# A change to a kernel

A Trainium2 kernel in Tile for eight cores. Each change is traced through the code before it is run; then its result is given, and at the end why.

## The inputs

From the reference program:

~~~python
D_MODEL = 1024
BATCH = 1
SEQ = 512
DEPTH = 1
SB_HEADS = 16
SB_HEAD_DIM = 64
SB_WIDTH = SB_HEADS * SB_HEAD_DIM
CONV_CHANNELS = D_MODEL
CONV_WIDTH = 31
D_FF = 2816
Q_BLOCK = 128
N_SUBLAYERS = 3
N_MOD = 3
MACARON_WEIGHT = 0.5
DEEPNORM_ALPHA = (2.0 * DEPTH) ** 0.25
DEEPNORM_BETA = (8.0 * DEPTH) ** -0.25
LN_EPS = 1e-5
IN_SPLITS = (SB_WIDTH, SB_WIDTH, SB_WIDTH, CONV_CHANNELS, CONV_CHANNELS, D_MODEL, D_MODEL)
IN_WIDTH = sum(IN_SPLITS)
kernel_name = "hybrid_stickbreak_conformer_macaron_deepnorm_adaln"
_first_inputs = setup_float32
~~~

The reference program's inputs, by name, type and shape, before any split over the cores:

~~~text
x: bfloat16 [1, 512, 1024]
c: bfloat16 [1, 1024]
w_ada: bfloat16 [1, 1024, 9216]
b_ada: bfloat16 [1, 9216]
ffn1_w_gu: bfloat16 [1, 1024, 5632]
ffn1_w_down: bfloat16 [1, 2816, 1024]
ln1_g: bfloat16 [1, 1024]
ln1_b: bfloat16 [1, 1024]
w_in: bfloat16 [1, 1024, 7168]
w_sb_out: bfloat16 [1, 1024, 1024]
conv_w: bfloat16 [1, 31, 1024]
conv_b: bfloat16 [1, 1024]
conv_ln_g: bfloat16 [1, 1024]
conv_ln_b: bfloat16 [1, 1024]
w_conv_out: bfloat16 [1, 1024, 1024]
w_out: bfloat16 [1, 1024, 1024]
ln2_g: bfloat16 [1, 1024]
ln2_b: bfloat16 [1, 1024]
ffn2_w_gu: bfloat16 [1, 1024, 5632]
ffn2_w_down: bfloat16 [1, 2816, 1024]
ln3_g: bfloat16 [1, 1024]
ln3_b: bfloat16 [1, 1024]
~~~

## The kernel

This version passes the check below.

~~~python
from concourse import mybir
import concourse.bass as bass
F32 = mybir.dt.float32
BF = mybir.dt.bfloat16
I32 = mybir.dt.int32
ACT = mybir.ActivationFunctionType
ALU = mybir.AluOpType
RG = [list(range(8))]
ALPHA = 2.0 ** 0.25
EPS = 1e-5
C = 256
NC = 2
COLS8 = ("core_a", "core_b", "hbm")
MMB = 4
ATB = 4
def input_shard_spec():
    return {
        "c": (None, COLS8),
        "w_ada": (None, COLS8, None),
        "ffn1_w_down": (None, COLS8, None),
        "ffn2_w_down": (None, COLS8, None),
        "conv_w": (None, None, COLS8),
        "conv_b": (None, COLS8),
    }
def kernel(tc, ins, outs):
    nc = tc.nc
    out = outs[0]
    with (
        tc.sbuf_pool(name="wts", bufs=1) as wp,
        tc.sbuf_pool(name="big", bufs=1) as bp,
        tc.sbuf_pool(name="tmp", bufs=2) as tp,
        tc.psum_pool(name="ps", bufs=4) as pp,
    ):
        G(nc, tc, ins, out, wp, bp, tp, pp).run()
def advance(g, n=1):
    for _ in range(n):
        next(g, None)
def drain(g):
    for _ in g:
        pass
def weave(main, *sides):
    for i, _ in enumerate(main):
        for at, g, n in sides:
            if at == i:
                advance(g, n)
def mix(*turns):
    left = [[g, n] for g, n in turns]
    while any(n for _, n in left):
        for t in left:
            if t[1]:
                advance(t[0])
                t[1] -= 1
class G:
    def __init__(self, nc, tc, ins, out, wp, bp, tp, pp):
        self.nc, self.tc, self.ins, self.out = nc, tc, ins, out
        self.wp, self.bp, self.tp, self.pp = wp, bp, tp, pp
        self.trig = {}
    def mm(self, shape, dt=F32):
        return self.pp.tile(shape, dt, name="mm", tag="mm", bufs=MMB)
    def att(self, shape, dt=F32):
        return self.pp.tile(shape, dt, name="att", tag="att", bufs=ATB)
    def bc(self, ap2, n):
        return ap2.unsqueeze(2).to_broadcast([ap2.shape[0], ap2.shape[1], n])
    def run(self):
        tc, bp = self.tc, self.bp
        recv = {}
        def rt(name, shape, dt=BF):
            recv[name] = bp.tile(shape, dt, name=name)
        rt("mA", [128, 8, 16], F32)
        rt("mB", [128, 8, 24], F32)
        rt("mC", [128, 8, 32], F32)
        for c in range(NC):
            rt(f"rs{c}", [128, 2, 8, 128])
            rt(f"u2{c}", [128, 8, 8, 32])
            rt(f"ca{c}", [128, 8, 32])
            rt(f"gt{c}", [128, 8, 64])
            rt(f"at{c}", [128, 8, 32])
        bufs = [t[:] for t in recv.values()]
        recv = {n: t[:].rearrange("p r b t -> p r (b t)") if n[0] == "u" else t[:] for n, t in recv.items()}
        for c in range(NC):
            rs, u = recv.pop(f"rs{c}"), recv[f"u2{c}"]
            recv[f"u3{c}"] = u
            for h in range(2):
                recv[f"rs1{c}{h}"] = recv[f"rs2{c}{h}"] = rs[:, h]
                recv[f"o{c}{h}"] = u[64 * h : 64 * h + 64]
        names = list(recv)
        with tc.collective(replica_groups=RG, shared_outs=bufs, sems=len(names)) as cc:
            self.cc = cc
            self.recv = recv
            self.sem = dict(zip(names, cc.sems))
            E = mybir.EngineType
            with tc.manual_schedule(engines={E.PE, E.Activation, E.DVE, E.Pool, E.SP}):
                self.body()
    def send(self, name, src, pattern, a2a):
        dst = self.recv[name]
        kw = {"rearrange": pattern} if a2a else {"repeat": pattern}
        inc = self.cc.remote_dma_broadcast_einops(dst, src, remote_sem=self.sem[name], **kw)
        self.trig[name] = self.cc.last_trigger
        self.cc.wait_inc(self.sem[name], inc, acquire=[dst])
    def preload(self, f):
        t = self.tp.tile([128, 1], F32, name="pl", tag="pl")
        self.nc.scalar.activation(t[:], self.onesm[:, 0:1], f)
    def warm(self, n):
        ps = self.mm([128, 128])
        for _ in range(n):
            self.nc.tensor.matmul(ps[:], lhsT=self.ident[:], rhs=self.ident[:], start=True, stop=True)
    def behind(self, load, name):
        t = self.trig[name]
        t = getattr(t, "ins", t)
        self.tc.add_manual_dep(
            load.ins, t.name, mybir.DependencyInfo(mybir.DependencyClass.Sync, mybir.DependencyReason.DATA), reason="gate"
        )
    def consts(self):
        nc, bp = self.nc, self.bp
        self.ident = bp.tile([128, 128], BF, name="ident")
        nc.gpsimd.memset(self.ident[:], 1.0)
        nc.gpsimd.affine_select(
            out=self.ident[:], in_=self.ident[:], pattern=[[-1, 128]], compare_op=ALU.is_equal,
            fill=0.0, base=0, channel_multiplier=1,
        )
        self.nones = bp.tile([128, 128], BF, name="nones")
        nc.gpsimd.memset(self.nones[:], -1.0)
        self.hbuf = bp.tile([128, 30 + 512], BF, name="hbuf")
        nc.gpsimd.memset(self.hbuf[:, 0:30], 0.0)
        self.onesm = bp.tile([128, 128], BF, name="onesm")
        nc.gpsimd.memset(self.onesm[:], 1.0 / 1024.0)
        self.ntri = bp.tile([128, 128], BF, name="ntri")
        nc.gpsimd.affine_select(
            out=self.ntri[:], in_=self.nones[:], pattern=[[-1, 128]], compare_op=ALU.is_ge,
            fill=0.0, base=0, channel_multiplier=1,
        )
        self.negm = bp.tile([128, 128], BF, name="negm")
        nc.gpsimd.memset(self.negm[:], -1e30)
        nc.gpsimd.affine_select(
            out=self.negm[:], in_=self.negm[:], pattern=[[-1, 128]], compare_op=ALU.is_ge,
            fill=0.0, base=0, channel_multiplier=1,
        )
    def loads_first(self):
        nc, wp, bp, ins = self.nc, self.wp, self.bp, self.ins
        self.wada = wp.tile([128, 72, 128], BF, name="wada", tag="early1")
        self.wf = self.wada[:].rearrange("p a b -> p (a b)")
        nc.sync.dma_start(out=self.wf[:, 0:2048], in_=ins["w_ada"][0][:, 0:2048])
        self.cT = bp.tile([128, 1], BF, name="cT")
        nc.scalar.dma_start(out=self.cT[:], in_=ins["c"].rearrange("o p -> p o"))
        self.xu = wp.tile([128, 8192], BF, name="xu", tag="early2")
        self.x = self.xu[:, 0:4096].rearrange("p (b d) -> p b d", b=4)
        self.u1 = self.xu[:, 4096:8192].rearrange("p (b d) -> p b d", b=8)
        self.xr = ins["x"][0].rearrange("(b p) d -> p b d", p=128)
        nc.sync.dma_start(out=self.x[:, 0:2, :], in_=self.xr[:, 0:2, :])
        self.va = bp.tile([72, 128], BF, name="va")
        nc.scalar.dma_start(out=self.va[:], in_=ins["b_ada"][0].rearrange("(i f) -> i f", i=72))
        self.pid = nc.sync.partition_id()
        self.wgu, self.wd = {}, {}
        self.load_gu(1, 0)
        self.vcw = bp.tile([32, 128], BF, name="vcw")
        self.vln = bp.tile([64, 128], BF, name="vln")
    LNV = ["ln1_g", "ln1_b", "ln2_g", "ln2_b", "conv_ln_g", "conv_ln_b", "ln3_g", "ln3_b"]
    def load_vecs(self, eng, a, b):
        for n in range(a, b):
            eng.dma_start(
                out=self.vln[8 * n : 8 * n + 8, :], in_=self.ins[self.LNV[n]][0].rearrange("(k p) -> k p", p=128)
            )
    def load_gu(self, n, j):
        nc, pid = self.nc, self.pid
        if j == 0:
            self.wgu[n] = self.wp.tile([128, 8, 2, 352], BF, name=f"wgu{n}", tag="wgu")
        src = self.ins[f"ffn{n}_w_gu"][0].rearrange("(k p) (j f) -> p k j f", p=128, j=2)
        return nc.sync.dma_start(out=self.wgu[n][:, :, j, :], in_=src[:, :, j, bass.ds(pid * 352, 352)])
    def load_d(self, n):
        nc = self.nc
        w = self.wd[n] = self.wp.tile([128, 3, 1024], BF, name=f"wd{n}", tag="wd")
        src = self.ins[f"ffn{n}_w_down"][0]
        r = nc.sync.dma_start(out=w[:, 0:2, :], in_=src[0:256, :].rearrange("(k p) d -> p k d", p=128))
        nc.sync.dma_start(out=w[0:96, 2, :], in_=src[256:352, :])
        return r
    def load_ada(self, a, b):
        return self.nc.sync.dma_start(out=self.wf[:, 128 * a : 128 * b], in_=self.ins["w_ada"][0][:, 128 * a : 128 * b])
    def load_win(self, cols):
        src = self.ins["w_in"][0].rearrange("(k p) (i f) -> p k i f", p=128, i=7)
        o = self.pid * 128
        return [
            self.nc.sync.dma_start(out=self.win[:, :, i, :], in_=src[:, :, i, bass.ds(o, 128)]) for i in cols
        ]
    def load_sq(self, name, tag, half):
        if half == 0:
            self.wo[name] = self.wp.tile([128, 8, 1024], BF, name=name, tag=tag)
        w = self.wo[name]
        src = self.ins[name][0].rearrange("(k p) f -> p k f", p=128)
        r = [
            self.nc.sync.dma_start(out=w[:, k : k + 2, :], in_=src[:, k : k + 2, :])
            for k in range(4 * half, 4 * half + 4, 2)
        ]
        return r[0]
    def mods_part(self, name, i0, n):
        nc, bp = self.nc, self.bp
        ps = self.mm([128, n])
        for i in range(n):
            nc.tensor.matmul(ps[:, i : i + 1], lhsT=self.wada[:, i0 + i, :], rhs=self.scT[:], start=True, stop=True)
        part = bp.tile([128, n], F32, name="part" + name)
        nc.vector.tensor_copy(part[:], ps[:])
        self.send(name, part[:], "R p i -> S p R i", False)
    def mods_sum(self, name, i0, n):
        nc, bp = self.nc, self.bp
        red = bp.tile([128, n], F32, name="red" + name)
        nc.vector.tensor_reduce(
            out=red[:], in_=self.recv[name].rearrange("p r i -> p i r"), op=ALU.add, axis=mybir.AxisListType.X
        )
        mod = bp.tile([128, n // 8, 8], F32, name="mod" + name)
        nc.vector.tensor_tensor(
            out=mod[:].rearrange("p i f -> p (i f)"), in0=red[:], in1=self.bada[:, i0 : i0 + n], op=ALU.add
        )
        return mod
    def t8(self, name):
        return self.bp.tile([128, 8], F32, name=name)
    def vec(self, n):
        return self.vln_t[:, 8 * n : 8 * n + 8]
    def fold(self, nm, n, sh, sc):
        nc, t8, vec = self.nc, self.t8, self.vec
        g, b, s = t8(f"G{nm}"), t8(f"B{nm}"), t8(f"s{nm}")
        nc.vector.tensor_scalar(out=s[:], in0=sc, scalar1=1.0, scalar2=None, op0=ALU.add)
        nc.vector.tensor_tensor(out=g[:], in0=vec(n), in1=s[:], op=ALU.mult)
        nc.vector.tensor_tensor(out=b[:], in0=vec(n + 1), in1=s[:], op=ALU.mult)
        nc.vector.tensor_tensor(out=b[:], in0=b[:], in1=sh, op=ALU.add)
        ag, ab = t8(f"ag{nm}"), t8(f"ab{nm}")
        nc.vector.tensor_scalar(out=ag[:], in0=vec(n), scalar1=ALPHA, scalar2=None, op0=ALU.mult)
        nc.vector.tensor_scalar(out=ab[:], in0=vec(n + 1), scalar1=ALPHA, scalar2=None, op0=ALU.mult)
        return g[:], b[:], ag[:], ab[:]
    def scaled(self, name, ap, f):
        t = self.t8(name)
        self.nc.vector.tensor_scalar(out=t[:], in0=ap, scalar1=f, scalar2=None, op0=ALU.mult)
        return t[:]
    def xstage(self, c, evac):
        nc = self.nc
        pss = []
        for f2 in range(4):
            ps = self.att([128, 2, C], BF)
            for i in range(2):
                fb = 2 * f2 + i
                for b in range(2):
                    nc.tensor.transpose(
                        ps[:, i, 128 * b : 128 * b + 128], self.x[:, 2 * c + b, 128 * fb : 128 * fb + 128], self.ident[:]
                    )
            pss.append(ps)
            if c == 0:
                yield
        for f2, ps in enumerate(pss):
            for i in range(2):
                fb = 2 * f2 + i
                o = self.u1[:, fb, C * c : C * c + C]
                if evac[fb] == "D":
                    nc.vector.tensor_scalar(
                        out=o, in0=ps[:, i], scalar1=self.sc1p[:, fb : fb + 1], scalar2=self.sh1[:, fb : fb + 1],
                        op0=ALU.mult, op1=ALU.add,
                    )
                else:
                    nc.scalar.activation(
                        o, ps[:, i], ACT.Identity, bias=self.sh1[:, fb : fb + 1], scale=self.sc1p[:, fb : fb + 1]
                    )
            if c == 1:
                yield
    def xown(self):
        nc, bp = self.nc, self.bp
        ps = self.mm([128, 8, 64], BF)
        for fb in range(8):
            nc.tensor.transpose(ps[:, fb, :], self.xo[:, 128 * fb : 128 * fb + 128], self.ident[0:64, 0:64])
        self.xoT = bp.tile([128, 8, 64], BF, name="xoT")
        nc.scalar.copy(self.xoT[:], ps[:])
    def ffn(self, n, c, rhs, gs, evac):
        nc = self.nc
        wgu, wd = self.wgu[n], self.wd[n]
        hT = self.tp.tile([128, 3, C], BF, name=f"hT{n}", tag="hT")
        sas = []
        for j in range(2):
            for m in range(3):
                M = 128 if m < 2 else 96
                p = self.mm([128, C])
                for k in range(8):
                    nc.tensor.matmul(
                        p[:M, :], lhsT=wgu[:, k, j, 128 * m : 128 * m + M], rhs=rhs(k), start=(k == 0), stop=(k == 7)
                    )
                if j == 0:
                    sa = self.tp.tile([128, C], F32, name="sa", tag="sa", bufs=4)
                    nc.scalar.activation(sa[:M, :], p[:M, :], ACT.Silu)
                    sas.append(sa)
                else:
                    nc.vector.tensor_tensor(out=hT[:M, m, :], in0=sas[m][:M, :], in1=p[:M, :], op=ALU.mult)
                yield
        snd = self.tp.tile([128, 2, 8, 4, 32], BF, name="snd", tag="snd")
        for fb in range(8):
            ps = self.mm([128, C])
            for k in range(3):
                K = 128 if k < 2 else 96
                nc.tensor.matmul(
                    ps[:], lhsT=wd[:K, k, 128 * fb : 128 * fb + 128], rhs=hT[:K, k, :], start=(k == 0), stop=(k == 2)
                )
            pv = ps[:].rearrange("p (s t) -> p s t", t=32)
            g = gs()
            if evac[fb] == "A":
                nc.scalar.activation(snd[:, fb // 4, :, fb % 4, :], pv, ACT.Copy, scale=g[:, fb : fb + 1])
            else:
                nc.vector.tensor_scalar(
                    out=snd[:, fb // 4, :, fb % 4, :], in0=pv, scalar1=g[:, fb : fb + 1], scalar2=None, op0=ALU.mult
                )
            if fb % 4 == 3:
                h = fb // 4
                self.send(f"rs{n}{c}{h}", snd[:, h].rearrange("p s b t -> p s (b t)"), "R p S f -> S p R f", True)
            yield
    def pre_norm(self, n, c, add):
        nc, tp = self.nc, self.tp
        ps = self.mm([128, 8, 32])
        pre = tp.tile([128, 8, 32], F32, name="pre", tag="pre")
        pb = tp.tile([128, 2, 8, 32], BF, name="pb", tag="pb")
        for h in range(2):
            fb = slice(4 * h, 4 * h + 4)
            r = self.recv[f"rs{n}{c}{h}"]
            for k in range(8):
                nc.tensor.matmul(
                    ps[:, fb, :].rearrange("p b t -> p (b t)"), lhsT=self.ident[:], rhs=r[:, k, :],
                    start=(k == 0), stop=(k == 7),
                )
            add(fb, ps[:, fb], pre[:, fb])
            nc.scalar.activation(pb[:, 1, fb], pre[:, fb], ACT.Square)
            nc.vector.tensor_copy(pb[:, 0, fb], pre[:, fb])
            yield
        return pre, pb
    def norm(self, pre, pb, g, b, odt, root=False, halves=False):
        nc, tp = self.nc, self.tp
        st = self.mm([128, 2, 32])
        if pre.dtype == BF:
            for i, src in ((0, pre), (1, pb[:, 1])):
                for fb in range(8):
                    nc.tensor.matmul(st[:, i, :], lhsT=self.onesm[:], rhs=src[:, fb, :], start=(fb == 0), stop=(fb == 7))
        else:
            for fb in range(8):
                nc.tensor.matmul(st[:], lhsT=self.onesm[:], rhs=pb[:, :, fb, :], start=(fb == 0), stop=(fb == 7))
        V = nc.vector
        def sm(name):
            return tp.tile([128, 32], F32, name=name, tag=name)
        s = tp.tile([128, 2, 32], F32, name="st", tag="st")
        V.tensor_copy(s[:], st[:])
        yield
        m2, v, y, t = sm("m2"), sm("v"), sm("y"), sm("t")
        V.tensor_tensor(out=m2[:], in0=s[:, 0, :], in1=s[:, 0, :], op=ALU.mult)
        yield
        d = tp.tile([128, 8, 32], F32, name="d", tag="d")
        V.scalar_tensor_tensor(out=v[:], in0=s[:, 1, :], scalar=EPS, in1=m2[:], op0=ALU.add, op1=ALU.subtract)
        yield
        if not root:
            V.tensor_tensor(out=d[:], in0=pre[:], in1=s[:, 0, :].unsqueeze(1).to_broadcast([128, 8, 32]), op=ALU.subtract)
            yield
        V.tensor_scalar(out=v[:], in0=v[:], scalar1=EPS, scalar2=None, op0=ALU.max)
        yield
        dg = tp.tile([128, 8, 32], F32, name="dg", tag="dg")
        if root:
            nc.gpsimd.tensor_tensor(
                out=d[:], in0=pre[:], in1=s[:, 0, :].unsqueeze(1).to_broadcast([128, 8, 32]), op=ALU.subtract
            )
            nc.gpsimd.tensor_tensor(out=dg[:], in0=d[:], in1=self.bc(g, 32), op=ALU.mult)
            nc.scalar.activation(t[:], v[:], ACT.Sqrt)
            V.reciprocal(out=y[:], in_=t[:])
            yield
        else:
            V.tensor_scalar(
                out=y[:].bitcast(I32), in0=v[:].bitcast(I32), scalar1=-0.5, scalar2=float(0x5F3759DF),
                op0=ALU.mult, op1=ALU.add,
            )
            yield
            V.tensor_tensor(out=dg[:], in0=d[:], in1=self.bc(g, 32), op=ALU.mult)
            yield
            for _ in range(2):
                V.tensor_tensor(out=t[:], in0=y[:], in1=y[:], op=ALU.mult)
                yield
                V.scalar_tensor_tensor(out=t[:], in0=t[:], scalar=-0.5, in1=v[:], op0=ALU.mult, op1=ALU.mult)
                yield
                V.scalar_tensor_tensor(out=y[:], in0=t[:], scalar=1.5, in1=y[:], op0=ALU.add, op1=ALU.mult)
                yield
        rb = y[:].unsqueeze(1).to_broadcast([128, 8, 32])
        o = tp.tile([128, 8, 32], odt, name="no", tag="no" + str(odt))
        for fb in (slice(0, 4), slice(4, 8)) if halves else (slice(0, 8),):
            n = fb.stop - fb.start
            V.tensor_tensor(out=dg[:, fb], in0=dg[:, fb], in1=y[:].unsqueeze(1).to_broadcast([128, n, 32]), op=ALU.mult)
            if not halves:
                yield
            V.tensor_tensor(out=o[:, fb], in0=dg[:, fb], in1=self.bc(b[:, fb], 32), op=ALU.add)
        return o, d, rb
    def ln_resid(self, c, pre, pb, tabs, uname, store):
        nc, tp = self.nc, self.tp
        g, b, ag, ab = tabs
        u, d, rb = yield from self.norm(pre, pb, g, b, BF)
        self.send(f"{uname}{c}", u[:].rearrange("p b t -> p (b t)"), "R p f -> S p R f", False)
        yield
        ax = tp.tile([128, 8, 32], F32, name="ax" + uname, tag="ax" + uname)
        nc.gpsimd.tensor_tensor(out=ax[:], in0=d[:], in1=rb, op=ALU.mult)
        nc.gpsimd.tensor_tensor(out=ax[:], in0=ax[:], in1=self.bc(ag, 32), op=ALU.mult)
        nc.gpsimd.tensor_tensor(out=ax[:], in0=ax[:], in1=self.bc(ab, 32), op=ALU.add)
        store[c] = ax
    def ln1(self, c):
        def add(fb, ps, out):
            self.nc.vector.scalar_tensor_tensor(
                out=out, in0=self.xoT[:, fb, 32 * c : 32 * c + 32], scalar=ALPHA, in1=ps, op0=ALU.mult, op1=ALU.add
            )
        pre, pb = yield from self.pre_norm(1, c, add)
        yield from self.ln_resid(c, pre, pb, self.t2, "u2", self.ax1)
        yield
    def win_step(self, c, which):
        nc = self.nc
        u = self.recv[f"u2{c}"].rearrange("p r (b t) -> p r b t", t=32)
        cols = slice(C * c, C * c + C)
        for w in which:
            if w == "t":
                pvt = self.mm([128, 2, 128], BF)
                for tb in range(2):
                    nc.tensor.transpose(pvt[:, tb, :], vT[:, 128 * tb : 128 * tb + 128], self.ident[:])
                nc.vector.tensor_copy(self.vt[:, 2 * c : 2 * c + 2, :], pvt[:])
                continue
            ps = self.mm([128, C])
            i = "qkvabGH".index(w)
            for k in range(8):
                nc.tensor.matmul(ps[:], lhsT=self.win[:, k, i, :], rhs=u[:, :, k, :], start=(k == 0), stop=(k == 7))
            if w == "b":
                th = self.tp.tile([128, C], F32, name="th", tag="th")
                nc.scalar.activation(th[:], ps[:], ACT.Tanh, scale=0.5)
            elif w == "a":
                nc.vector.scalar_tensor_tensor(
                    out=self.hbuf[:, 30 + C * c : 30 + C * c + C], in0=th[:], scalar=1.0, in1=ps[:],
                    op0=ALU.add, op1=ALU.mult,
                )
            elif w == "q":
                nc.vector.tensor_scalar(
                    out=self.qT[:, cols], in0=ps[:], scalar1=0.125, scalar2=None, op0=ALU.mult
                )
            elif w == "k":
                nc.vector.tensor_copy(self.kT[:, cols], ps[:])
            elif w == "v":
                vT = self.tp.tile([128, C], BF, name="vT", tag="vT")
                nc.vector.tensor_copy(vT[:], ps[:])
            else:
                j = "GH".index(w)
                if j == 0:
                    gs = self.tp.tile([128, 8, 2, 32], BF, name="gs", tag="gs")
                nc.scalar.activation(gs[:, :, j, :], ps[:].rearrange("p (s t) -> p s t", t=32), ACT.Tanh, scale=0.5)
                if j == 1:
                    self.send(f"gt{c}", gs[:].rearrange("p s j t -> p (s j t)"), "R p (S f) -> S p R f", True)
            yield
    def taps(self, c, js):
        acc = self.acc[c] = self.tp.tile([128, C], F32, name="acc", tag="acc")
        for n, j in enumerate(js):
            h = self.hbuf[:, C * c + j : C * c + j + C]
            w = self.cw[:, j : j + 1]
            if n == 0:
                self.nc.gpsimd.tensor_scalar(out=acc[:], in0=h, scalar1=w, scalar2=0.5, op0=ALU.mult, op1=ALU.mult)
            else:
                t = self.tp.tile([128, C], F32, name="tap", tag="tap")
                self.nc.gpsimd.tensor_scalar(out=t[:], in0=h, scalar1=w, scalar2=0.5, op0=ALU.mult, op1=ALU.mult)
                self.nc.gpsimd.tensor_tensor(out=acc[:], in0=acc[:], in1=t[:], op=ALU.add)
            yield
    def conv(self, c, js):
        nc = self.nc
        ps = self.mm([128, C])
        for j in js:
            nc.tensor.matmul(
                ps[:], lhsT=self.diag[:, j, :], rhs=self.hbuf[:, C * c + j : C * c + j + C],
                start=(j == js[0]), stop=(j == js[-1]),
            )
            if j != js[-1]:
                yield
        cs = self.tp.tile([128, C], BF, name="cs", tag="cs")
        nc.vector.scalar_tensor_tensor(
            out=cs[:], in0=ps[:], scalar=self.convb, in1=self.acc[c][:], op0=ALU.add, op1=ALU.add
        )
        self.send(f"ca{c}", cs[:], "R p (S t) -> S p R t", True)
        yield
    def conv_ln(self, c):
        nc, tp = self.nc, self.tp
        pre = self.recv[f"ca{c}"]
        pb = tp.tile([128, 2, 8, 32], BF, name="pb", tag="pb")
        nc.scalar.activation(pb[:, 1], pre, ACT.Square)
        yield
        h, _, _ = yield from self.norm(pre, pb, self.hcg, self.hcb, F32)
        yield
        th = tp.tile([128, 8, 32], F32, name="cth", tag="cth")
        nc.scalar.activation(th[:], h[:], ACT.Tanh)
        yield
        s = tp.tile([128, 8, 32], BF, name="cslu", tag="cslu")
        nc.vector.scalar_tensor_tensor(out=s[:], in0=th[:], scalar=1.0, in1=h[:], op0=ALU.add, op1=ALU.mult)
        self.cs[c] = s
        yield
    def attention(self, c):
        nc, tp = self.nc, self.tp
        nj = 2 * (c + 1)
        t0 = C * c
        lo = [max(0, 128 * j - t0) for j in range(nj)]
        pairs = [list(range(b, b + 2)) for b in range(0, nj, 2)]
        zs, sbs, ws = {}, {}, {}
        def act(out, ps, pr, f):
            if 128 * pr[1] < t0:
                nc.scalar.activation(out[:], ps[:], f)
                return
            for n, j in enumerate(pr):
                nc.scalar.activation(out[:, n, lo[j] :], ps[:, n, lo[j] :], f)
        for h in range(2):
            hp = slice(64 * h, 64 * h + 64)
            for pr in pairs:
                ps = self.att([128, 2, C])
                for n, j in enumerate(pr):
                    nc.tensor.matmul(
                        ps[:, n, lo[j] :], lhsT=self.kT[hp, 128 * j : 128 * j + 128], rhs=self.qT[hp, t0 + lo[j] : t0 + C],
                        start=(n == 0), stop=True, skip_group_check=True,
                    )
                    if 128 * j >= t0:
                        nc.tensor.matmul(
                            ps[:, n, lo[j] : lo[j] + 128], lhsT=self.ident[:], rhs=self.negm[:],
                            start=False, stop=True, skip_group_check=True,
                        )
                sb = tp.tile([128, 2, C], BF, name="sb", tag="sb", bufs=4)
                act(sb, ps, pr, ACT.Softplus)
                for n, j in enumerate(pr):
                    zs[h, j], sbs[h, j] = (ps, n), (sb, n)
            yield
        for h in range(2):
            for pr in pairs:
                for j in pr:
                    ps, n = zs[h, j]
                    for jj in range(j, nj):
                        sb, nn = sbs[h, jj]
                        nc.tensor.matmul(
                            ps[:, n, lo[jj] :], lhsT=(self.ntri if jj == j else self.nones)[:], rhs=sb[:, nn, lo[jj] :],
                            start=False, stop=True, skip_group_check=True,
                        )
                w = tp.tile([128, 2, C], BF, name="w", tag="w", bufs=4)
                act(w, ps, pr, ACT.Exp)
                for n, j in enumerate(pr):
                    ws[h, j] = (w, n)
            yield
        po = self.mm([128, C])
        for h in range(2):
            hp = slice(64 * h, 64 * h + 64)
            for j in range(nj):
                w, n = ws[h, j]
                nc.tensor.matmul(
                    po[hp, lo[j] :], lhsT=self.vt[:, j, 64 * h : 64 * h + 64], rhs=w[:, n, lo[j] :],
                    start=(j == 0), stop=(j == nj - 1), skip_group_check=True,
                )
        ao = tp.tile([128, C], BF, name="ao", tag="ao")
        nc.scalar.copy(ao[:], po[:])
        self.send(f"at{c}", ao[:], "R p (S t) -> S p R t", True)
        yield
    def proj(self, name, rhs):
        ps = self.mm([128, 8, 32])
        w = self.wo[name]
        for fb in range(8):
            for k in range(8):
                self.nc.tensor.matmul(
                    ps[:, fb, :], lhsT=w[:, k, 128 * fb : 128 * fb + 128], rhs=rhs[:, k, :], start=(k == 0), stop=(k == 7)
                )
        return ps
    def merge(self, c):
        nc, tp = self.nc, self.tp
        g = self.recv[f"gt{c}"]
        a = tp.tile([128, 8, 32], F32, name="ma", tag="ma")
        b = tp.tile([128, 8, 32], F32, name="mb", tag="mb")
        m = tp.tile([128, 8, 32], BF, name="mo", tag="mo")
        pc = self.proj("w_conv_out", self.cs[c])
        nc.vector.scalar_tensor_tensor(out=b[:], in0=g[:, :, 32:64], scalar=1.0, in1=pc[:], op0=ALU.add, op1=ALU.mult)
        yield
        py = self.proj("w_sb_out", self.recv[f"at{c}"])
        nc.vector.scalar_tensor_tensor(out=a[:], in0=g[:, :, 0:32], scalar=1.0, in1=py[:], op0=ALU.add, op1=ALU.mult)
        nc.vector.tensor_tensor(out=m[:], in0=a[:], in1=b[:], op=ALU.add)
        yield
        po = self.proj("w_out", m)
        pre = tp.tile([128, 8, 32], F32, name="pre", tag="pre")
        nc.vector.tensor_tensor(out=a[:], in0=po[:], in1=self.bc(self.hg2, 32), op=ALU.mult)
        nc.vector.tensor_tensor(out=pre[:], in0=a[:], in1=self.ax1[c][:], op=ALU.add)
        pb = tp.tile([128, 2, 8, 32], BF, name="pb", tag="pb")
        nc.scalar.activation(pb[:, 1], pre[:], ACT.Square)
        nc.vector.tensor_copy(pb[:, 0], pre[:])
        yield
        yield from self.ln_resid(c, pre, pb, self.t3, "u3", self.ax2)
        yield
    def final(self, c):
        nc, tp = self.nc, self.tp
        def add(fb, ps, out):
            nc.vector.tensor_tensor(out=out, in0=ps, in1=self.ax2[c][:, fb], op=ALU.add)
        if c == 1:
            self.preload(ACT.Sqrt)
        pre, pb = yield from self.pre_norm(2, c, add)
        o, _, _ = yield from self.norm(pre, pb, self.vec(6), self.vec(7), BF, root=c == 1, halves=c == 1)
        yield
        pt = self.mm([128, 2, 128], BF)
        os_ = tp.tile([128, C], BF, name="os", tag="os")
        dst = self.out[0, C * c : C * c + C, :].rearrange("(r t) (q f) -> q t r f", t=32, q=4)
        for e in range(2):
            ep = slice(64 * e, 64 * e + 64)
            for fb in range(4 * e, 4 * e + 4):
                q, h = fb // 2, fb % 2
                nc.tensor.transpose(pt[32 * q : 32 * q + 32, h, :], o[:, fb, :], self.ident[:], tile_position=(0, 32 * q))
            nc.vector.tensor_copy(os_[ep], pt[ep].rearrange("p h f -> p (h f)"))
            if e == 0 and c == 0:
                continue
            for k in range(e + 1 if c == 0 else 1):
                k = k if c == 0 else e
                self.send(f"o{c}{k}", os_[64 * k : 64 * k + 64], "R p f -> S p R f", False)
        yield
        for q in range(4):
            oa = self.recv[f"o{c}{q // 2}"]
            (nc.sync if q % 2 == 0 or c == 0 else nc.scalar).dma_start(
                out=dst[q], in_=oa[32 * (q % 2) : 32 * (q % 2) + 32]
            )
        yield
    def body(self):
        nc, bp, wp = self.nc, self.bp, self.wp
        self.consts()
        self.loads_first()
        self.qT = bp.tile([128, 512], BF, name="qT")
        self.kT = bp.tile([128, 512], BF, name="kT")
        self.vt = bp.tile([128, 4, 128], BF, name="vt")
        self.win = wp.tile([128, 8, 7, 128], BF, name="win")
        self.ax1, self.ax2, self.cs, self.wo, self.acc = {}, {}, {}, {}, {}
        self.scT = bp.tile([128, 1], BF, name="scT")
        nc.scalar.activation(self.scT[:], self.cT[:], ACT.Silu)
        self.warm(26)
        self.mods_part("mA", 0, 16)
        self.warm(6)
        self.behind(self.load_ada(16, 40), "mA")
        self.load_gu(1, 1)
        self.load_d(1)
        nc.sync.dma_start(out=self.x[:, 2:4, :], in_=self.xr[:, 2:4, :])
        self.xo = bp.tile([64, 1024], BF, name="xo")
        for c in range(2):
            nc.sync.dma_start(
                out=self.xo[32 * c : 32 * c + 32, :], in_=self.ins["x"][0, bass.ds(self.pid * 32 + C * c, 32), :]
            )
        nc.scalar.dma_start(out=self.vcw[0:31, :], in_=self.ins["conv_w"][0])
        nc.scalar.dma_start(out=self.vcw[31:32, :], in_=self.ins["conv_b"][:, :])
        self.load_vecs(nc.scalar, 0, 3)
        pv = self.mm([128, 72], BF)
        nc.tensor.transpose(pv[:], self.va[:], self.ident[0:72, 0:72])
        xa = self.xstage(0, "DADADADD")
        advance(xa, 4)
        self.warm(14)
        self.bada = bp.tile([128, 72], F32, name="bada")
        nc.vector.tensor_copy(self.bada[:], pv[:])
        mod = self.mods_sum("mA", 0, 16)
        self.sh1 = mod[:, 0, :]
        self.sc1p = self.t8("sc1p")
        nc.vector.tensor_scalar(out=self.sc1p[:], in0=mod[:, 1, :], scalar1=1.0, scalar2=None, op0=ALU.add)
        drain(xa)
        self.load_vecs(nc.scalar, 3, 8)
        self.diag = bp.tile([128, 31, 128], BF, name="diag")
        cw = bp.tile([128, 32], F32, name="cw")
        self.convb = cw[:, 31:32]
        self.cw = cw
        def diags(eng, a, b):
            for j in range(a, b):
                eng.tensor_scalar(
                    out=self.diag[:, j, :], in0=self.ident[:], scalar1=cw[:, j : j + 1], scalar2=0.5,
                    op0=ALU.mult, op1=ALU.mult,
                )
        def conv_weights():
            pv = self.mm([128, 32], BF)
            nc.tensor.transpose(pv[:], self.vcw[:], self.ident[0:32, 0:32])
            nc.vector.tensor_copy(cw[:], pv[:])
            diags(nc.vector, 20, 31)
            yield
        def mid_mods():
            self.mods_part("mB", 16, 24)
            self.behind(self.load_win((4, 3, 0))[0], "mB")
            diags(nc.gpsimd, 4, 16)
            yield
            pv = self.mm([128, 64], BF)
            nc.tensor.transpose(pv[:], self.vln[:], self.ident[0:64, 0:64])
            self.vln_t = bp.tile([128, 64], F32, name="vln_t")
            nc.vector.tensor_copy(self.vln_t[:], pv[:])
            mod = self.mods_sum("mB", 16, 24)
            self.hg1 = self.scaled("hg1", mod[:, 0, :], 0.5)
            yield
            self.t2 = self.fold("2", 0, mod[:, 1, :], mod[:, 2, :])
            self.hcg = self.scaled("hcg", self.vec(4), 0.5)
            self.hcb = self.scaled("hcb", self.vec(5), 0.5)
            yield
        mods = mid_mods()
        xb = self.xstage(1, "DADADADA")
        weave(
            self.ffn(1, 0, lambda k: self.u1[:, k, 0:C], lambda: self.hg1, "ADADADAD"),
            (1, conv_weights(), 1), (1, mods, 1), (5, mods, 1), *[(i, xb, 1) for i in (6, 7, 8, 9)],
        )
        diags(nc.gpsimd, 16, 20)
        ld = self.load_win((1, 2, 5, 6))
        self.behind(ld[0], "rs101")
        self.xown()
        advance(mods)
        l1a, l1b = self.ln1(0), self.ln1(1)
        weave(
            self.ffn(1, 1, lambda k: self.u1[:, k, C : 2 * C], lambda: self.hg1, "AAAAAAAA"),
            *[(i, l1a, n) for i, n in ((0, 1), (1, 1), (2, 6), (3, 6), (4, 3))],
        )
        drain(l1a)
        self.behind(self.load_ada(40, 72), "rs111")
        self.load_sq("w_conv_out", "early2", 0)
        def last_mods():
            self.mods_part("mC", 40, 32)
            yield
            mod = self.mods_sum("mC", 40, 32)
            self.hg2 = self.scaled("hg2", mod[:, 0, :], 0.5)
            self.hg3 = self.scaled("hg3", mod[:, 3, :], 0.5)
            self.t3 = self.fold("3", 2, mod[:, 1, :], mod[:, 2, :])
            yield
        mods = last_mods()
        at0, at1 = self.attention(0), self.attention(1)
        c0, c1 = self.conv_ln(0), self.conv_ln(1)
        PA, PB = 4, 7
        tp0, tp1 = self.taps(0, range(PA)), self.taps(1, range(PB))
        weave(
            self.win_step(0, "baqkvGtH"),
            (1, tp0, 3), *[(i, l1b, n) for i, n in ((0, 1), (1, 1), (2, 4), (3, 6), (4, 6))], (5, mods, 1), (6, at0, 2),
        )
        advance(tp0, 2)
        drain(l1b)
        self.behind(self.load_sq("w_conv_out", "early2", 1), "u21")
        cv = self.conv(0, range(PA, 31))
        advance(cv, 12)
        advance(mods, 1)
        drain(cv)
        self.behind(self.load_sq("w_sb_out", "early1", 0), "ca0")
        self.load_sq("w_sb_out", "early1", 1)
        advance(at0, 2)
        weave(
            self.win_step(1, "baGHqkvt"),
            (0, c0, 1), (1, c0, 4), (1, at0, 1), (1, tp1, PB), (2, c0, 6), (3, c0, 3), (4, c0, 3), (5, at1, 2), (6, c0, 1),
        )
        drain(c0)
        self.behind(self.load_sq("w_out", "wout", 0), "at0")
        self.load_sq("w_out", "wout", 1)
        drain(self.conv(1, range(PB, 31)))
        self.behind(self.load_gu(2, 0), "ca1")
        self.load_gu(2, 1)
        self.load_d(2)
        mg0, mg1 = self.merge(0), self.merge(1)
        advance(mg0)
        advance(c1)
        advance(mg0)
        advance(c1, 6)
        advance(at1)
        advance(c1, 10)
        advance(mg0)
        advance(at1)
        advance(c1)
        advance(mg0)
        advance(at1)
        advance(mg0, 1)
        self.preload(ACT.Silu)
        advance(mg0, 13)
        drain(c1)
        drain(mg0)
        advance(mg1, 3)
        f0, f1 = self.final(0), self.final(1)
        u = self.recv["u30"].rearrange("p r (b t) -> p r b t", t=32)
        weave(
            self.ffn(2, 0, lambda k: u[:, :, k, :], lambda: self.hg3, "AAAAADAD"),
            *[(i, mg1, n) for i, n in ((1, 6), (2, 6), (3, 1), (5, 4))],
        )
        drain(mg1)
        u_ = self.recv["u31"].rearrange("p r (b t) -> p r b t", t=32)
        weave(
            self.ffn(2, 1, lambda k: u_[:, :, k, :], lambda: self.hg3, "AAAAADAD"),
            *[(i, f0, n) for i, n in ((1, 1), (2, 1), (3, 5), (4, 5), (5, 5), (13, 1))],
        )
        advance(f1, 1)
        drain(f0)
        self.warm(8)
        advance(f1, 2)
        self.warm(34)
        drain(f1)
~~~

## The check

Each version is built for the chip and then run in the instruction-level simulator with its race detector on. The run must end, and the outputs must be finite and agree with the reference within bounds. A version can fail by a data race, a semaphore race, a deadlock, NaN or inf, wrong values, a read of memory that it has not written, or a refusal by the build. The simulator fills memory that was never written with NaN and refuses most reads of bytes that still belong to an earlier tile. Tile gives a tile its slot at its first write; tiles of one tag take their slots in the order in which the code first writes them, while other ready work may be reordered; a deadlock over slots is found when the kernel is built. The race detector takes semaphore waits and drains, with what follows from them, as order. Queue order serves between TensorE's matmuls and transposes, except in the row-tile case below; on another engine it does not order a compute instruction's write after an earlier compute instruction's read, whatever the distance. It also counts as data races, when nothing orders them, two engines on one PSUM bank and 32-partition quadrant, reads included; two matmuls from different row tiles of one tiling mode into one bank and quadrant; and two Pool instructions in which different Q7 cores both read or both write the same 16 partitions, the cores being counted from each operand's start partition. A wait on an engine's compute instruction covers its earlier compute instructions. Most reads of SBUF or PSUM bytes last written under another tensor's name are refused, padding included.

## Change 1, to the kernel above

~~~diff
--- before.py
+++ after.py
@@ -151,7 +151,7 @@
         nc.scalar.dma_start(out=self.va[:], in_=ins["b_ada"][0].rearrange("(i f) -> i f", i=72))
         self.pid = nc.sync.partition_id()
         self.wgu, self.wd = {}, {}
-        self.load_gu(1, 0)
+        self.load_gu(1, 0, slice(0, 4))
         self.vcw = bp.tile([32, 128], BF, name="vcw")
         self.vln = bp.tile([64, 128], BF, name="vln")
     LNV = ["ln1_g", "ln1_b", "ln2_g", "ln2_b", "conv_ln_g", "conv_ln_b", "ln3_g", "ln3_b"]
@@ -160,12 +160,14 @@
             eng.dma_start(
                 out=self.vln[8 * n : 8 * n + 8, :], in_=self.ins[self.LNV[n]][0].rearrange("(k p) -> k p", p=128)
             )
-    def load_gu(self, n, j):
+    def load_gu(self, n, j, ks=slice(0, 8)):
         nc, pid = self.nc, self.pid
-        if j == 0:
+        if n not in self.wgu:
             self.wgu[n] = self.wp.tile([128, 8, 2, 352], BF, name=f"wgu{n}", tag="wgu")
         src = self.ins[f"ffn{n}_w_gu"][0].rearrange("(k p) (j f) -> p k j f", p=128, j=2)
-        return nc.sync.dma_start(out=self.wgu[n][:, :, j, :], in_=src[:, :, j, bass.ds(pid * 352, 352)])
+        return nc.sync.dma_start(
+            out=self.wgu[n][:, ks, j, :], in_=src[:, ks, j, bass.ds(pid * 352, 352)]
+        )
     def load_d(self, n):
         nc = self.nc
         w = self.wd[n] = self.wp.tile([128, 3, 1024], BF, name=f"wd{n}", tag="wd")
@@ -554,19 +556,26 @@
                     ps[:, fb, :], lhsT=w[:, k, 128 * fb : 128 * fb + 128], rhs=rhs[:, k, :], start=(k == 0), stop=(k == 7)
                 )
         return ps
-    def merge(self, c):
+    def merge(self, c, order):
         nc, tp = self.nc, self.tp
         g = self.recv[f"gt{c}"]
         a = tp.tile([128, 8, 32], F32, name="ma", tag="ma")
         b = tp.tile([128, 8, 32], F32, name="mb", tag="mb")
         m = tp.tile([128, 8, 32], BF, name="mo", tag="mo")
-        pc = self.proj("w_conv_out", self.cs[c])
-        nc.vector.scalar_tensor_tensor(out=b[:], in0=g[:, :, 32:64], scalar=1.0, in1=pc[:], op0=ALU.add, op1=ALU.mult)
-        yield
-        py = self.proj("w_sb_out", self.recv[f"at{c}"])
-        nc.vector.scalar_tensor_tensor(out=a[:], in0=g[:, :, 0:32], scalar=1.0, in1=py[:], op0=ALU.add, op1=ALU.mult)
-        nc.vector.tensor_tensor(out=m[:], in0=a[:], in1=b[:], op=ALU.add)
-        yield
+        for w in order:
+            if w == "c":
+                pc = self.proj("w_conv_out", self.cs[c])
+                nc.vector.scalar_tensor_tensor(
+                    out=b[:], in0=g[:, :, 32:64], scalar=1.0, in1=pc[:], op0=ALU.add, op1=ALU.mult
+                )
+            else:
+                py = self.proj("w_sb_out", self.recv[f"at{c}"])
+                nc.vector.scalar_tensor_tensor(
+                    out=a[:], in0=g[:, :, 0:32], scalar=1.0, in1=py[:], op0=ALU.add, op1=ALU.mult
+                )
+            if w == order[1]:
+                nc.vector.tensor_tensor(out=m[:], in0=a[:], in1=b[:], op=ALU.add)
+            yield
         po = self.proj("w_out", m)
         pre = tp.tile([128, 8, 32], F32, name="pre", tag="pre")
         nc.vector.tensor_tensor(out=a[:], in0=po[:], in1=self.bc(self.hg2, 32), op=ALU.mult)
@@ -618,10 +627,11 @@
         self.ax1, self.ax2, self.cs, self.wo, self.acc = {}, {}, {}, {}, {}
         self.scT = bp.tile([128, 1], BF, name="scT")
         nc.scalar.activation(self.scT[:], self.cT[:], ACT.Silu)
-        self.warm(26)
+        self.warm(18)
         self.mods_part("mA", 0, 16)
         self.warm(6)
-        self.behind(self.load_ada(16, 40), "mA")
+        self.behind(self.load_gu(1, 0, slice(4, 8)), "mA")
+        self.load_ada(16, 40)
         self.load_gu(1, 1)
         self.load_d(1)
         nc.sync.dma_start(out=self.x[:, 2:4, :], in_=self.xr[:, 2:4, :])
@@ -637,7 +647,7 @@
         nc.tensor.transpose(pv[:], self.va[:], self.ident[0:72, 0:72])
         xa = self.xstage(0, "DADADADD")
         advance(xa, 4)
-        self.warm(14)
+        self.warm(6)
         self.bada = bp.tile([128, 72], F32, name="bada")
         nc.vector.tensor_copy(self.bada[:], pv[:])
         mod = self.mods_sum("mA", 0, 16)
@@ -692,7 +702,7 @@
         l1a, l1b = self.ln1(0), self.ln1(1)
         weave(
             self.ffn(1, 1, lambda k: self.u1[:, k, C : 2 * C], lambda: self.hg1, "AAAAAAAA"),
-            *[(i, l1a, n) for i, n in ((0, 1), (1, 1), (2, 6), (3, 6), (4, 3))],
+            *[(i, l1a, n) for i, n in ((0, 1), (1, 1), (2, 5), (3, 4), (4, 4))],
         )
         drain(l1a)
         self.behind(self.load_ada(40, 72), "rs111")
@@ -708,13 +718,13 @@
         mods = last_mods()
         at0, at1 = self.attention(0), self.attention(1)
         c0, c1 = self.conv_ln(0), self.conv_ln(1)
-        PA, PB = 4, 7
+        PA, PB = 5, 3
         tp0, tp1 = self.taps(0, range(PA)), self.taps(1, range(PB))
         weave(
             self.win_step(0, "baqkvGtH"),
             (1, tp0, 3), *[(i, l1b, n) for i, n in ((0, 1), (1, 1), (2, 4), (3, 6), (4, 6))], (5, mods, 1), (6, at0, 2),
         )
-        advance(tp0, 2)
+        drain(tp0)
         drain(l1b)
         self.behind(self.load_sq("w_conv_out", "early2", 1), "u21")
         cv = self.conv(0, range(PA, 31))
@@ -723,47 +733,60 @@
         drain(cv)
         self.behind(self.load_sq("w_sb_out", "early1", 0), "ca0")
         self.load_sq("w_sb_out", "early1", 1)
+        mg0, mg1 = self.merge(0, "sc"), self.merge(1, "cs")
         advance(at0, 2)
-        weave(
-            self.win_step(1, "baGHqkvt"),
-            (0, c0, 1), (1, c0, 4), (1, at0, 1), (1, tp1, PB), (2, c0, 6), (3, c0, 3), (4, c0, 3), (5, at1, 2), (6, c0, 1),
-        )
+        wb = self.win_step(1, "baGHqkvt")
+        advance(wb, 1)
+        advance(c0, 1)
+        advance(wb, 1)
+        drain(tp1)
+        advance(c0, 5)
+        advance(at0)
+        cv = self.conv(1, range(PB, 31))
+        advance(cv, 10)
+        advance(c0, 11)
+        drain(cv)
+        self.behind(self.load_sq("w_out", "wout", 0), "ca1")
+        self.load_sq("w_out", "wout", 1)
         drain(c0)
-        self.behind(self.load_sq("w_out", "wout", 0), "at0")
-        self.load_sq("w_out", "wout", 1)
-        drain(self.conv(1, range(PB, 31)))
+        advance(wb, 2)
+        advance(c1)
+        advance(wb, 1)
+        advance(c1, 3)
+        advance(wb, 1)
+        advance(at1, 2)
+        advance(c1, 12)
+        advance(mg0)
+        advance(mg0)
+        advance(wb, 1)
+        advance(mg0)
+        advance(wb, 1)
         self.behind(self.load_gu(2, 0), "ca1")
         self.load_gu(2, 1)
         self.load_d(2)
-        mg0, mg1 = self.merge(0), self.merge(1)
-        advance(mg0)
-        advance(c1)
-        advance(mg0)
-        advance(c1, 6)
-        advance(at1)
-        advance(c1, 10)
-        advance(mg0)
         advance(at1)
         advance(c1)
-        advance(mg0)
+        advance(mg0, 1)
+        advance(c1)
         advance(at1)
-        advance(mg0, 1)
+        advance(mg0, 6)
+        advance(mg1)
+        advance(at1)
         self.preload(ACT.Silu)
-        advance(mg0, 13)
+        advance(mg0, 7)
         drain(c1)
         drain(mg0)
-        advance(mg1, 3)
         f0, f1 = self.final(0), self.final(1)
         u = self.recv["u30"].rearrange("p r (b t) -> p r b t", t=32)
         weave(
             self.ffn(2, 0, lambda k: u[:, :, k, :], lambda: self.hg3, "AAAAADAD"),
-            *[(i, mg1, n) for i, n in ((1, 6), (2, 6), (3, 1), (5, 4))],
+            *[(i, mg1, n) for i, n in ((0, 1), (1, 1), (2, 6), (3, 3), (4, 3), (5, 4))],
         )
         drain(mg1)
         u_ = self.recv["u31"].rearrange("p r (b t) -> p r b t", t=32)
         weave(
             self.ffn(2, 1, lambda k: u_[:, :, k, :], lambda: self.hg3, "AAAAADAD"),
-            *[(i, f0, n) for i, n in ((1, 1), (2, 1), (3, 5), (4, 5), (5, 5), (13, 1))],
+            *[(i, f0, n) for i, n in ((1, 1), (2, 1), (3, 4), (4, 4), (5, 7), (13, 1))],
         )
         advance(f1, 1)
         drain(f0)
~~~

### Trace

1. Hunks in order.
 - `load_gu` takes `ks`. `wgu1` (tag `wgu`) gets its j=0 half in two DMAs, k 0..3 and 4..7.
 - `merge` takes `order`, so the two projections can swap. It touches `ma`, `mb`, `mo` and the `mm` banks.
 - `warm` counts shrink, and the gate on `mA` moves from `load_ada(16, 40)` to the second `wgu1` quarter.
 - The `l1a` step counts change.
 - `PA, PB = 5, 3` replaces `4, 7`. This alters the tap ranges, `acc`, `tap`, and the `diag` indices read by `conv`.
 - The second half (`win_step(1)`, `c0`, `c1`, `cv`, `at0`, `at1`, `mg0`, `mg1`) is sequenced anew. It touches tags `mm`, `att`, `pb`, `acc`, `vT`, `w`, `sb` and `wout`.
 - The `mg1` and `f0` step counts change.

2. `wgu1`. Is any k slice unread or unwritten? The first call writes `[:, 0:4, 0, :]`, the second `[:, 4:8, 0, :]`, and `load_gu(1, 1)` with the default slice writes `[:, 0:8, 1, :]`. Source and destination are both [128, 4, 352]. `if n not in self.wgu` makes the tile once for n=1. For n=2 it is made in `load_gu(2, 0)`, after every `ffn(1, ...)` read has been issued. The reads `wgu[:, k, j, ...]` for k 0..7 are fully covered.

3. Gate. `self.behind(self.load_gu(1, 0, slice(4, 8)), "mA")` comes after `mods_part("mA", 0, 16)`, so `self.trig["mA"]` exists. `load_ada(16, 40)` writes columns 2048..5119 of `wf`, disjoint from 0..2047 that `mA` reads. Its loss of a gate changes time only. The shorter `warm` runs drop matmuls that nothing reads.

4. `l1a`. `ln1` yields 2 (`pre_norm`) + 14 (`norm`) + 1 (send) + 1 = 18. The weave now takes 1+1+5+4+4 = 15 and `drain(l1a)` finishes, against 17 before. The consumer `u20` is first read in `win_step(0)`, after the drain, so the order of writing and reading in the code stands.

5. `PA = 5`. `taps(0, range(5))` yields 5; the weave takes 3 and `drain(tp0)` the other 2. `self.acc[0]` is complete before `conv(0, range(5, 31))` ends. That conv reads `self.diag[:, j, :]` for j = 5..30.

6. `PB = 3`. `taps(1, range(3))` covers j = 0, 1, 2. `cv = self.conv(1, range(PB, 31))` runs j = 3, 4, ..., 30. On the first trip j = 3 the matmul has `lhsT=self.diag[:, 3, :]`, `start=True`. Who writes `diag[:, 3, :]`? The writers are `diags(nc.vector, 20, 31)` in `conv_weights` (20..30), `diags(nc.gpsimd, 4, 16)` in `mid_mods` (4..15) and `diags(nc.gpsimd, 16, 20)` (16..19). Their union is 4..30. The diff touches none of these three lines.

7. Does anything else fill that slice? `self.diag = bp.tile([128, 31, 128], BF, name="diag")` sits alone under its tag in a pool with `bufs=1`. There is no memset of it; the only writes to `diag` are those in `diags`. Before the change the lowest j read was min(4, 7) = 4, equal to the lowest written. Now it is 3. So columns 384..511 of `diag` in each partition are read by TensorE with nothing ever stored there.

8. What follows from the read? The bytes hold the simulator's NaN fill. The product would put NaN into all 256 columns of `ps`, then into `cs`, `ca1`, `conv_ln(1)`, `merge(1)` and the second half of the output. The read itself comes before all of that and happens on every core and every schedule.

9. Could the build stop first, in a slot cycle? The new sequence is walked by hand.
 - `conv_ln` yields 18: 1 for `pb`, 14 in `norm`, then 3.
 - `c0`: 1, 5, 11, then the drain for step 18, which stores `self.cs[0]`.
 - `mg0` order "sc" reads `cs[0]` on its second advance, after that.
 - `c1`: 1, 3, 12, 1, 1 = 18, so `cs[1]` exists before `advance(mg1)` runs "c".

10. `mm` has 4 slots. The long-lived tile is `conv(1)`'s `ps`, held from `advance(cv, 10)` to `drain(cv)`. Between them only `advance(c0, 11)` runs (steps 7..17), which allocates no PSUM. `c0`'s `st` was copied out at its step 2, and `at0`'s `po` was copied before `cv` began. Every other `mm` tile is filled and read within one step, so no first write needs a slot whose last reader comes later in the code.

11. `att` has 4 slots. `at1` takes two per head, four in all, in `advance(at1, 2)`; `at0`'s two were finished by its `Exp` step. `sb` has 4 buffers: `at0` used two, and `at1`'s four reuse them once `at0` is done. `kT` and `qT` for c=1 are written by "q" and "k", both issued before `advance(at1, 2)`. `vt` is written at "t", before `at1`'s last step uses it.

12. `pb` has 2 buffers: `c0`, `c1`, `mg0`, `mg1`. `c0`'s is last read at its step 2; `mg0`'s `pb` comes after `c0`'s drain. `mg1`'s follows `c1`, which read its own at step 2. `acc` holds two tiles for two chunks. `tp1` is drained after "a" of `wb`, so `hbuf[:, 286:542]` is issued before the taps read `hbuf` from column 256.

13. `load_sq("w_out", ...)` is gated on `ca1`, whose trigger exists after `drain(cv)`; the tile is the only one under `wout`, and `mg0` reads it on its third advance. `w == order[1]` holds on the second trip for both "sc" and "cs", so `m` is formed from both `a` and `b`.

14. `mg1`: one step before the weave, then 1+1+6+3+3+4 with a drain behind. `at1`'s fifth step, which sends `at1`, precedes the weave's first `mg1` step "s". `f0` takes 1+1+4+4+7+1 = 18, as before (1+1+5+5+5+1), and is then drained. No semaphore is shared or given a second increment by the reorder.

15. Weighing. The reorder, gates and slots close on the lines above. The one fault is certain: `conv(1, range(3, 31))` reads `diag[:, 3, :]`, while `diags` begins at 4. The forecast is a read of never-written memory, met at the first matmul of the second conv; should it instead be caught by value, it would appear as NaN there. No earlier build failure was found.

Verdict before the run: it reads memory that it has not written, or goes out of bounds (chance of passing: 3 in 100).

### Result

The version read memory that it had not written, or went out of bounds.

~~~text
concourse.bass_interp.WorkerFailure: Worker process crashed during simulation: 1 (exit code 1), 3 (exit code 1), 4 (exit code 1), 5 (exit code 1), 6 (exit code 1), 7 (exit code 1), 8 (exit code 1)
Worker 1 raised RuntimeError: Attempt to read data for sbuf tensor diag_270 (id: 44) accessed memory that's uninitialized
(The other workers' errors are in this exception's `raised`, and on stderr.)
~~~

## Trying a fix

Steps 6 and 7 of the trace found it: worker 1's `diag_270` (id 44), "uninitialized", is the `diag` tile, whose slice 3 `PB = 3` brings into `conv(1, range(PB, 31))`. To keep the new tap split the repair must write slice 3; lowering the first bound in `mid_mods` does this.

~~~diff
--- before.py
+++ after.py
@@ -676,5 +676,5 @@
             self.mods_part("mB", 16, 24)
             self.behind(self.load_win((4, 3, 0))[0], "mB")
-            diags(nc.gpsimd, 4, 16)
+            diags(nc.gpsimd, 3, 16)
             yield
             pv = self.mm([128, 64], BF)
~~~

The three `diags` calls now cover 3..30, which holds both conv ranges, 5..30 and 3..30. Column 3 of `cw` is ready, since `conv_weights` is advanced before `mods` at the same turn. The added Pool instruction starts at partition 0 like its neighbours and takes no new space. The remaining risk is a race in the reordered second half, which the crash could have hidden; the walk of its tags and sends shows none. Chance of passing: 90 in 100.

The patched version passed the check.

The run confirms that writing slice 3 closes the fault, and that no second one was hidden in the reordered half in the simulator; the patched version was not run on a chip. The patch cures: tap 3 gets a real diagonal made from `cw`, and no order is added. It gives up no part of the change and costs one more Pool instruction. No other `diags` range needs mending.

## Why change 1 failed

The rule comes from the check's text: a version can fail by a read of memory that it has not written. Before the change, `PA, PB = 4, 7` made 4 the lowest index read, the same as the lowest written, and that alone protected the conv.

On a chip (not run) the code settles it: tap 3 of the second half would be weighted by whatever lay in those SBUF bytes, so the outputs would be wrong.

The trace in hindsight. The forecast was right. Step 6 decided it, and step 7 closed off any other writer.

Step 10 is false where it says "Every other `mm` tile is filled and read within one step". `pre_norm` makes one `ps` and yields between its two halves, so that tile spans two steps in `ln1` and `final`, and the `ps` of `conv(0)` also lives across yields. The patched version shares this code and built and passed, so no slot deadlock came of it. The recounts of 18, 14 and the 15 against 17 hold.

The doubt in step 15 is settled: the read was refused before any NaN was reported. Step 14's semaphore claim was not tested by the failing run, but the patched version carries the same lines and passed.

To carry over. When a split point between two ways of computing terms moves, compare the new lowest and highest index each consumer reads with the ranges in every line that prepares its table.
